# A change to a kernel

A Trainium2 kernel in Tile. Each change is traced through the code before it is run; then its result is given, and at the end why.

## The inputs

From the reference program:

~~~python
D_MODEL = 2048
BATCH = 1
SEQ = 256
DEPTH = 1
ATTN_HEADS = 8
ATTN_HEAD_DIM = 128
ATTN_WIDTH = ATTN_HEADS * ATTN_HEAD_DIM
MOBA_BLOCK = 256
MOBA_TOPK = 3
MOBA_Q_CHUNK = 32
RWKV_HEAD_DIM = 64
RWKV_WIDTH = D_MODEL - ATTN_WIDTH
RWKV_HEADS = RWKV_WIDTH // RWKV_HEAD_DIM
DECAY_LORA = 96
AAA_LORA = 96
GATE_LORA = 256
RWKV_GN_EPS = RWKV_HEAD_DIM * 1e-5
PEER_HEADS = 8
PEER_NKEYS = 128
PEER_EXPERTS = PEER_NKEYS * PEER_NKEYS
PEER_DKEY = 256
PEER_HALF = PEER_DKEY // 2
PEER_TOPK = 16
PEER_TOK_CHUNK = 128
RMS_EPS = 1e-6
NEG = -1e30
RWKV_COLS = 3 * RWKV_WIDTH + DECAY_LORA + AAA_LORA + GATE_LORA
IN_COLS = 3 * ATTN_WIDTH + RWKV_COLS
kernel_name = "hymba_moba_rwkv7_peer_block"
_drawn_inputs = setup_inputs
def setup_inputs(seed: int = 0) -> dict:
    key = jax.random.key(seed)
    ks = jax.random.split(key, 22)
    f32 = jnp.float32
    nrm = lambda kk, shape, sc: jax.random.normal(kk, shape, f32) * sc
    L = DEPTH
    return {
        'x': nrm(ks[0], (BATCH, SEQ, D_MODEL), 1.0),
        'norm1_g': 1.0 + nrm(ks[1], (L, D_MODEL), 0.02),
        'w_in': nrm(ks[2], (L, D_MODEL, IN_COLS), D_MODEL ** -0.5),
        'rwkv_mu': jax.random.uniform(ks[3], (L, RWKV_COLS), f32),
        'rwkv_w0': jnp.tile(jnp.linspace(-6.0, -1.0, RWKV_HEAD_DIM, dtype=f32), RWKV_HEADS)[None]
                   + nrm(ks[4], (L, RWKV_WIDTH), 0.1),
        'rwkv_w2': nrm(ks[5], (L, DECAY_LORA, RWKV_WIDTH), 0.1 * DECAY_LORA ** -0.5),
        'rwkv_a0': nrm(ks[6], (L, RWKV_WIDTH), 0.5),
        'rwkv_a2': nrm(ks[7], (L, AAA_LORA, RWKV_WIDTH), AAA_LORA ** -0.5),
        'rwkv_g2': nrm(ks[8], (L, GATE_LORA, RWKV_WIDTH), GATE_LORA ** -0.5),
        'rwkv_k_k': 0.85 + nrm(ks[9], (L, RWKV_WIDTH), 0.02),
        'rwkv_k_a': 1.0 + nrm(ks[10], (L, RWKV_WIDTH), 0.02),
        'rwkv_r_k': nrm(ks[11], (L, RWKV_HEADS, RWKV_HEAD_DIM), 0.1),
        'rwkv_ln_g': 1.0 + nrm(ks[12], (L, RWKV_WIDTH), 0.02),
        'rwkv_ln_b': nrm(ks[13], (L, RWKV_WIDTH), 0.02),
        'w_out': nrm(ks[14], (L, ATTN_WIDTH + RWKV_WIDTH, D_MODEL), D_MODEL ** -0.5),
        'norm2_g': 1.0 + nrm(ks[15], (L, D_MODEL), 0.02),
        'peer_wq': nrm(ks[16], (L, D_MODEL, PEER_HEADS * PEER_DKEY), D_MODEL ** -0.5),
        'peer_sub_keys': nrm(ks[17], (L, PEER_HEADS, 2, PEER_NKEYS, PEER_HALF), PEER_HALF ** -0.5),
        'peer_u': nrm(ks[18], (L, PEER_EXPERTS, D_MODEL), D_MODEL ** -0.5),
        'peer_v': nrm(ks[19], (L, PEER_EXPERTS, D_MODEL), PEER_HEADS ** -0.5),
        'final_g': 1.0 + nrm(ks[20], (D_MODEL,), 0.02),
    }
def setup_inputs(seed=0):
    import zlib
    import numpy as np
    out = dict(_drawn_inputs(seed))
    spreads = {}
    factors = {'rwkv_w2': 7.986,
     'rwkv_k_k': 43.116,
     'rwkv_k_a': 3.342,
     'rwkv_ln_g': 9.62,
     'rwkv_ln_b': 17.092,
     'final_g': 23.649,
     'norm2_g': 10.425}
    for name, (base, spread) in spreads.items():
        noise = np.random.default_rng([zlib.crc32(name.encode()), seed]).standard_normal(out[name].shape)
        drawn = base * np.exp(spread * noise) if base else spread * noise
        out[name] = __import__('jax').numpy.asarray(drawn.astype(out[name].dtype))
    for name, factor in factors.items():
        out[name] = (out[name] * factor).astype(out[name].dtype)
    return out
~~~

## The kernel

This version passes the check below. Parts that the changes do not touch are left out, as marked.

~~~python
import math
from contextlib import ExitStack
import numpy as np
import concourse.bass as bass
import concourse.tile as tile
from concourse import mybir
from concourse._compat import with_exitstack
F32 = mybir.dt.float32
F32R = mybir.dt.float32r
BF16 = mybir.dt.bfloat16
I32 = mybir.dt.int32
U32 = mybir.dt.uint32
AF = mybir.ActivationFunctionType
ALU = mybir.AluOpType
AX = mybir.AxisListType
PSUM = bass.MemoryType.PSUM
DRAM = bass.MemoryType.DRAM
P = 128
S = 256
D = 2048
KT = D // P
HK = KT // 2
AH = 8
RJ = 8
CH = 64
NC = S // CH
LOR = 96
EPS = 1e-6
GN_EPS = 64 * 1e-5
CDEC = math.exp(-0.5)
NKEY = 128
TOPK = 16
NEXP = NKEY * NKEY
BIG = -1e30
C_N1, C_N2, C_NF = 0, 16, 32
C_MR, C_MK, C_MV, C_MW, C_MA, C_MG = 48, 56, 64, 72, 73, 74
C_W0, C_A0, C_KK, C_KA, C_RK, C_LG, C_LB = 76, 84, 92, 100, 108, 116, 124
NCOL = 132
K_ID, K_BO, K_ONE = 0, 128, 256
K_MSK = 384
K_LV = K_MSK + 320
K_M1T = K_LV + 6 * 128
K_HM = K_M1T + 128
K_RS = K_HM + 128
K_AL = K_RS + NC * (CH + 1)
K_IO = K_AL + 512
K_E = K_IO + 128
K_SU = K_E + 128
NK = K_SU + 128
C0, C1, MID, DN = 28, 28, 52, 2
B1, BM = C0 * 128, (C0 + C1) * 128
BT = BM + 128 * 128
ROW = 257
# ... lines 54 to 59 left out
    same = p[:, None] // 64 == p[None] // 64
# ... lines 61 to 82 left out
def col128(a):
    return np.asarray(a).reshape(-1, P).T
def blocks(w, width):
    n = w.shape[1] // width
    return np.ascontiguousarray(w.reshape(2, HK, P, n, width).transpose(3, 0, 2, 1, 4))
def pack(x, norm1_g, w_in, rwkv_mu, rwkv_w0, rwkv_w2, rwkv_a0, rwkv_a2, rwkv_g2,
         rwkv_k_k, rwkv_k_a, rwkv_r_k, rwkv_ln_g, rwkv_ln_b, w_out, norm2_g,
         peer_wq, peer_sub_keys, peer_u, peer_v, final_g):
    A = lambda a: np.asarray(a)
# ... lines 92 to 106 left out
    return {
        "x": np.ascontiguousarray(A(x)[0].reshape(S, KT, P).transpose(2, 1, 0)),
        "cols": cols,
        "consts": consts(),
        "w_lora": blocks(w[:, o + 3072:o + 3072 + 2 * LOR], LOR),
        "w_gate": blocks(w[:, o + 3072 + 2 * LOR:], P),
        "w_rkv": blocks(np.ascontiguousarray(rw.reshape(D, 3, RJ, P).transpose(0, 2, 1, 3)).reshape(D, -1), P),
        "w_qkv": blocks(np.ascontiguousarray(w[:, :o].reshape(D, 3, AH, P).transpose(0, 2, 1, 3)).reshape(D, -1), P),
        "w2": np.ascontiguousarray(A(rwkv_w2)[0]),
        "a2": np.ascontiguousarray(A(rwkv_a2)[0]),
# ... lines 117 to 119 left out
        "w_out": np.ascontiguousarray(A(w_out)[0].reshape(KT // 2, 2, P, 4, 512).transpose(3, 0, 2, 1, 4)),
        "wq": blocks(A(peer_wq)[0], P),
        "sk": np.ascontiguousarray(A(peer_sub_keys)[0].transpose(3, 0, 1, 2).reshape(P, 16, NKEY)),
        "u": np.ascontiguousarray(u.reshape(NKEY, NKEY, 2, HK, P).transpose(1, 2, 4, 3, 0)),
        "v": np.ascontiguousarray(A(peer_v)[0].reshape(NKEY, NKEY, D)),
    }
_INS = ["x", "cols", "consts", "w_lora", "w_gate", "w_rkv", "w_qkv", "w2", "a2", "g2",
        "x_rows", "final_g", "w_out", "wq", "sk", "u", "v"]
@with_exitstack
def block_kernel(ctx: ExitStack, tc: tile.TileContext, x, cols, consts, w_lora, w_gate, w_rkv, w_qkv,
                 w2, a2, g2, x_rows, final_g, w_out, wq, sk, u, v, out, dbg=None, stage=9):
    nc = tc.nc
    dbg = dbg or {}
    T = S
    BW = 8 * S
    SYNC = mybir.DependencyInfo(mybir.DependencyClass.Sync, mybir.DependencyReason.DATA)
    cp = ctx.enter_context(tc.tile_pool(name="cp", bufs=1))
    dp = ctx.enter_context(tc.tile_pool(name="dp", bufs=1, space=DRAM))
    raws = ctx.enter_context(tc.tile_pool(name="raws", bufs=3))
    spl = ctx.enter_context(tc.tile_pool(name="spl", bufs=2))
    mp = ctx.enter_context(tc.tile_pool(name="mp", bufs=1))
    gate_d = dp.tile([P, KT, BW], F32, name="gate_d")
    rows_d = dp.tile([BT + NEXP, ROW], F32, name="rows_d")
    h_d = dp.tile([S, D], F32, name="h_d")
    def cc(base, j=0):
        return cs[:, base + j:base + j + 1]
# ... lines 146 to 148 left out
    ORDER = [("r", 0), ("r", 1)] + [x for j in range(2, RJ) for x in (("r", j), ("a", j - 2))] + [("a", AH - 2), ("a", AH - 1)]
    blocks_ = [(w_gate, m) for m in range(2)]
    for what, n in ORDER:
        blocks_ += [((w_rkv if what == "r" else w_qkv), 3 * n + i) for i in range(3)]
    halves += [(w[m, i].rearrange("p k c -> p (k c)"), HK * P) for w, m in blocks_ for i in range(2)]
    KP = (4, 5, 6, 7, 0, 1, 2, 3)
# ... lines 155 to 160 left out
    def prefetch():
# ... lines 162 to 165 left out
        raw = raws.tile([P, HK * P], F32, tag="raw", name="raw")
# ... lines 167 to 170 left out
        else:
            hi = pool.tile([P, HK * P], F32R, tag="whi", name="whi")
            lo = pool.tile([P, HK * P], F32R, tag="wlo", name="wlo")
# ... lines 174 to 176 left out
    def half():
        while len(state["ready"]) < 2 and state["next"] < len(halves):
            prefetch()
        return state["ready"].pop(0)
    def gemm_half(ps, width, xh, xl, kts, first, last):
        hi, lo = half()
        for k, kt in enumerate(kts):
            a, b = hi[:, k * width:(k + 1) * width], lo[:, k * width:(k + 1) * width]
            nc.tensor.matmul(ps, a, xh(kt), start=first and k == 0, stop=False)
            nc.tensor.matmul(ps, a, xl(kt), start=False, stop=False)
            state["mm"] = nc.tensor.matmul(ps, b, xh(kt), start=False, stop=last and k == HK - 1)
            if k % 4 == 3:
                yield
    def together(pss, width, xh, xl):
        for i in range(2):
            for ps in pss:
                yield from gemm_half(ps, width, xh, xl, range(i * HK, (i + 1) * HK), i == 0, i == 1)
    def gemm(ps, width, xh, xl):
        for i in range(2):
            yield from gemm_half(ps, width, xh, xl, range(i * HK, (i + 1) * HK), i == 0, i == 1)
    def gemm_wide(ps, xk):
        for i in range(2):
            hi, lo = half()
            for k in range(HK):
                x_ = xk(i * HK + k)
                nc.tensor.matmul(ps.rearrange("p z t -> p (z t)"), hi[:, k * P:(k + 1) * P],
                                 x_.rearrange("p z t -> p (z t)"), start=i + k == 0, stop=False, skip_group_check=True)
                state["mm"] = nc.tensor.matmul(ps[:, 0, :], lo[:, k * P:(k + 1) * P], x_[:, 0, :], start=False,
                                               stop=i == 1 and k == HK - 1, skip_group_check=True)
                if k % 4 == 3:
                    yield
    def split(hi, lo, src):
        nc.scalar.activation(hi, src, AF.Copy)
        nc.vector.tensor_tensor(lo, src, hi.bitcast(F32), op=ALU.subtract)
    def split_scaled(hi, lo, src, col):
        nc.scalar.activation(hi, src, AF.Copy, scale=col)
        nc.vector.scalar_tensor_tensor(lo, src, col, hi.bitcast(F32), op0=ALU.mult, op1=ALU.subtract)
    TW = NC * (CH + 1)
    XB = 2
    RING = {"x": 4, "e": 12, "n": 6, "r": 3, "k": 3, "v": 3, "y": 2, "b": 2}
    def tmp(name, ring="e"):
        return w1.tile([P, TW], F32, tag="t" + ring, bufs=RING[ring], name=name)
    eps_t = cp.tile([P, 1], F32, name="eps_t")
    nc.vector.memset(eps_t, EPS)
    warm1 = cp.tile([P, 1], F32, name="warm1")
    nc.scalar.activation(warm1, eps_t, AF.Sqrt)
    cs = cp.tile([P, NCOL], F32, name="cs")
    nc.sync.dma_start(cs, cols)
    xT = mp.tile([P, KT, S], F32, tag="mh", name="xT")
    ml = mp.tile([P, KT, S], F32R, tag="ml", name="ml")
# ... lines 227 to 232 left out
    kb = cp.tile([P, 384], F32, name="kb")
    ident, bones, ones = kb[:, 0:128], kb[:, 128:256], kb[:, 256:384]
    xps = ExitStack()
    xp = xps.enter_context(tc.tile_pool(name="xp", bufs=1))
    ph1 = ExitStack()
    p1 = ph1.enter_context(tc.tile_pool(name="p1", bufs=1))
    w1 = ph1.enter_context(tc.tile_pool(name="w1", bufs=1))
    pps = ExitStack()
    pp = pps.enter_context(tc.tile_pool(name="pp", bufs=1, space=PSUM))
    BANKS = {"gm": 2, "mm": 1, "pw": 1, "px": 1, "pc": 1, "ch": 2}
    def bank(tag, shape=None):
        return pp.tile(shape or [P, S], F32, tag=tag, bufs=BANKS[tag], name="ps_" + tag)
    xh = xp.tile([P, KT, S], F32R, tag="xh", name="xh")
    xl = xp.tile([P, KT, S], F32R, tag="xl", name="xl")
    xhk, xlk = (lambda kt: xh[:, kt, :]), (lambda kt: xl[:, kt, :])
    rstd1 = p1.tile([P, S], F32, name="rstd1")
    for kt in range(KT):
        split_scaled(xh[:, kt, :], xl[:, kt, :], xT[:, kt, :], cc(C_N1, kt))
    def spread(dst, sums, make):
        ps = bank("mm")
        for t in range(2):
            r_ = make([P, 2])
            nc.vector.tensor_reduce(r_[:, 0:1], sums[t], axis=AX.X, op=ALU.add)
            nc.scalar.activation(r_[:, 0:1], r_[:, 0:1], AF.Sqrt, scale=1.0 / D, bias=eps_t)
            nc.vector.reciprocal(r_[:, 1:2], r_[:, 0:1])
            dg = make([P, P])
            nc.vector.tensor_scalar(dg, ident, r_[:, 1:2], None, op0=ALU.mult)
            yield
            nc.tensor.matmul(ps[:, t * P:(t + 1) * P], ones, dg, start=(t == 0), stop=(t == 1), skip_group_check=True)
        nc.scalar.activation(dst, ps, AF.Copy)
    for kt in range(KT):
        sq = rstd1 if kt == 0 else tmp("sq1")[:, :S]
        nc.gpsimd.tensor_tensor(sq, xT[:, kt, :], xT[:, kt, :], op=ALU.mult)
        if kt:
            nc.gpsimd.tensor_tensor(rstd1, rstd1, sq, op=ALU.add)
    def first_norm():
        ps = bank("mm")
        with tc.issue_after(state["mm"].ins):
            nc.tensor.matmul(ps, ones, rstd1, start=True, stop=True)
        sd1 = tmp("sd1", "x")[:, :S]
        nc.scalar.activation(sd1, ps, AF.Sqrt, scale=1.0 / D, bias=eps_t)
        nc.vector.reciprocal(rstd1, sd1)
    mh = mp.tile([P, KT, S], F32R, tag="mh", name="mh")
    kr = p1.tile([P, NK - 384], F32, name="kr")
    def kc(base, n):
        return kr[:, base - 384:base - 384 + n]
    bo64 = p1.tile([P, P], F32, name="bo64")
    gneps = p1.tile([P, 1], F32, name="gneps")
    nc.vector.memset(gneps, GN_EPS)
    lor = p1.tile([P, 4, S], F32, name="lor")
    zt = p1.tile([P, ROW], F32, name="zt")
    nc.gpsimd.memset(zt, 0.0)
    wms = [p1.tile([P, NC, P], F32, name=f"wm{i}") for i in range(1, 6)]
    for w in wms:
        nc.gpsimd.memset(w, 0.0)
    W = lambda name, shape, bufs=1: w1.tile(shape, F32, tag=name, bufs=bufs, name=name)
    def c4(t):
        return t.rearrange("p (c t) -> p c t", c=NC)
# ... lines 291 to 296 left out
    def bd(dst, src):
        nc.gpsimd.tensor_tensor(dst.rearrange("p c (h t) -> p c h t", h=2),
                                src.unsqueeze(2).to_broadcast([P, NC, 2, CH]), hm4, op=ALU.mult)
    def mixed(ps, width, mucol, dst):
        ext = tmp("ext", "x")[:, :S + 1]
        nc.gpsimd.memset(ext[:width, 0:1], 0.0)
        nc.vector.tensor_tensor(ext[:width, 1:], ps[:width], rstd1[:width], op=ALU.mult)
        df = tmp("df", "x")[:, :S]
        nc.gpsimd.tensor_tensor(df[:width], ext[:width, :S], ext[:width, 1:], op=ALU.subtract)
        nc.vector.scalar_tensor_tensor(dst, df[:width], mucol[:width], ext[:width, 1:], op0=ALU.mult, op1=ALU.add)
    def rwkv(j, r, k, vv):
        cols_j = slice(j * P, (j + 1) * P)
        while tokens["e"] < 1:
            yield
        tokens["e"] -= 1
        l2 = W("l2", [P, 2, P], 2)
        nc.gpsimd.dma_start(l2[:LOR, 0, :], w2[:, cols_j])
        nc.gpsimd.dma_start(l2[:LOR, 1, :], a2[:, cols_j])
        ps = bank("mm")
        nc.tensor.matmul(ps, l2[:LOR, 0, :], lor[:LOR, 0, :], start=True, stop=True)
        sg = tmp("sg").rearrange("p (c t) -> p c t", c=NC)
        nc.gpsimd.memset(sg[:, :, 0:1], 0.0)
        nc.scalar.activation(sg[:, :, 1:], c4(ps), AF.Sigmoid, bias=cc(C_W0, j))
        yield
# ... lines 321 to 350 left out
        nc.vector.scalar_tensor_tensor(k2, am, 1.0, k, op0=ALU.add, op1=ALU.mult)
        while tokens["m"] < 1:
            yield
        tokens["m"] -= 1
# ... lines 355 to 386 left out
        M = W("M", [P, NC, 320], 2)
# ... lines 388 to 398 left out
        XT = W("XT", [P, NC, 128], 2)
# ... lines 400 to 411 left out
        for i in range(1, 6):
            n = 1 << i
            nblk = P // (2 * n)
            lo_ = lambda t: t.rearrange("p c (b z i) -> p c b z i", z=2, i=n)[:, :, :, 0, :]
            hi_ = lambda t: t.rearrange("p c (b z i) -> p c b z i", z=2, i=n)[:, :, :, 1, :]
            o4 = lambda t: t.rearrange("p c (b i) -> p c b i", i=n)
            wm = wms[i - 1]
            X = W("X", [P, NC, 128], XB)
            nc.vector.transpose(X.rearrange("p c s -> p (c s)"), XT.rearrange("p c s -> p (c s)"))
            pw = bank("pw", [P, NC, CH])
            for c in range(NC):
                nc.tensor.matmul(o4(pw)[:, c], M[:, c, 0:128], lo_(X)[:, c], start=(c == 0), stop=(c == NC - 1),
                                 skip_group_check=True)
            nc.vector.tensor_tensor(lo_(wm), o4(pw), lo_(lv(i).unsqueeze(1)).to_broadcast([P, NC, nblk, n]), op=ALU.mult)
            yield
            px = bank("px", [P, NC, CH])
# ... lines 428 to 433 left out
        Z = None
        for c in range(NC):
            pr = bank("ch", [P, 128])
            if Z is not None:
                nc.tensor.matmul(pr, Z, ar[:, c, :], start=True, stop=False)
            nc.tensor.matmul(pr, tm[2][:, c, :], M[:, c, 192:320], start=Z is None, stop=True)
            rb = W("rb", [P, 2, CH], 3)
# ... lines 441 to 454 left out
            if c < NC - 1:
                pz = bank("ch", [P, 128])
                nc.tensor.matmul(pz, tm[1][:, c, :], tm[2][:, c, :], start=True, stop=False)
                nc.tensor.matmul(pz, tm[0][:, c, :], sa, start=False, stop=True)
                f = fc[:, c, :]
                Zn = W("Z", [P, 128], 3)
                if Z is None:
                    nc.vector.tensor_scalar(Zn, pz, f, None, op0=ALU.mult)
                else:
                    zf = W("zf", [P, 128], 3)
                    nc.scalar.activation(zf, Z, AF.Copy, scale=f)
                    nc.vector.scalar_tensor_tensor(Zn, pz, f, zf, op0=ALU.mult, op1=ALU.add)
                Z = Zn
# ... lines 468 to 475 left out
        gg = W("gg", [P, 2, P], 2)
        nc.gpsimd.dma_start(gg, g2[:, :, cols_j])
        d2 = tmp("d2", "n")[:, :S]
        nc.scalar.activation(d2, dy, AF.Square)
# ... lines 480 to 491 left out
        ps = bank("mm")
        nc.tensor.matmul(ps, gg[:, 0, :], lor[:, 2, :], start=True, stop=False)
        nc.tensor.matmul(ps, gg[:, 1, :], lor[:, 3, :], start=False, stop=True)
        og = tmp("og", "n")[:, :S]
        nc.vector.tensor_tensor(og, o, ps, op=ALU.mult)
# ... lines 497 to 501 left out
    def attn(h, qkv):
        scale = P ** -0.5
        slope = 2.0 ** (-(h + 1.0))
        while tokens["m"] < 1:
            yield
        tokens["m"] -= 1
        R = W("M", [P, NC, 320], 2).rearrange("p a b -> p (a b)")
# ... lines 509 to 538 left out
        po = bank("mm")
        nc.tensor.matmul(po, vt[:, 0, :], pT[:, 0, :], start=True, stop=False)
        nc.tensor.matmul(po[:, P:], vt[:, 1, :], pT[:, 1, P:], start=False, stop=True)
        split(mh[:, h, :], ml[:, h, :], po)
        if "at" in dbg:
            at = tmp("at", "n")[:, :S]
            nc.scalar.activation(at, po, AF.Copy)
            nc.sync.dma_start(dbg["at"][:, h, :], at)
        tokens["m"] += 1
        yield
    live = []
# ... lines 550 to 552 left out
    def clear(n):
        for _ in range(n):
            i = len(zero)
            if i < BT // P // 8:
                zero.append(nc.sync.dma_start(gv[:, 8 * i:8 * i + 8, :], zt.unsqueeze(1).to_broadcast([P, 8, ROW])))
    def products():
        pss = [bank(b, [P, S]) for b in ("pw", "px")]
        for n, _ in enumerate(together([ps[:LOR] for ps in pss], LOR, xhk, xlk)):
# ... lines 561 to 567 left out
        for n, _ in enumerate(gemm(psg[1], P, xhk, xlk)):
# ... lines 569 to 589 left out
        def head(h):
            got = []
            for i in range(3):
                ps = bank("gm")
                yield from gemm(ps, P, xhk, xlk)
                dst = tmp("qkv"[i] + "a", "rkv"[i])[:, :S]
                nc.vector.tensor_tensor(dst, ps, rstd1, op=ALU.mult)
                got.append(dst)
            live.append(attn(h, got))
            clear(1)
        for k, (what, n) in enumerate(ORDER):
            while len(live) > 4:
                step_all()
            if what == "a":
                state["pools"] = [spl]
            yield from (pair if what == "r" else head)(n)
    def step_all(most=4):
        for g in list(live[:most]):
            if next(g, 0) == 0:
                live.remove(g)
    def deal(main):
        for _ in main:
            step_all()
    deal(products())
    def output():
        for m in range(4):
            pss = [bank("gm" if m % 2 == 0 else ("pw", "px")[t], [P, 512]) for t in range(2)]
            for n, kp in enumerate(KP):
                if m == 0 and n == 4:
                    yield "attention"
                hi, lo = half()
                for q in range(2):
                    kt = 2 * kp + q
                    for t in range(2):
                        ts_ = slice(t * P, (t + 1) * P)
                        first, last = n == 0 and q == 0, n == 7 and q == 1
                        wh, wl = hi[:, q * 512:(q + 1) * 512], lo[:, q * 512:(q + 1) * 512]
                        nc.tensor.matmul(pss[t], mh[:, kt, ts_], wh, start=first, stop=False)
                        nc.tensor.matmul(pss[t], mh[:, kt, ts_], wl, start=False, stop=False)
                        nc.tensor.matmul(pss[t], ml[:, kt, ts_], wh, start=False, stop=last)
                    yield
            yield m, pss
    while any(g.__name__ == "rwkv" for g in live):
        step_all()
    outs = output()
    for got in outs:
        if got == "attention":
            break
        step_all()
    while live:
        step_all()
    ph1.close()
# ... lines 642 to 645 left out
    ap_ = ctx.enter_context(tc.tile_pool(name="ap", bufs=16))
    spl3 = ctx.enter_context(tc.tile_pool(name="spl3", bufs=1))
    state["pools"] = [spl, spl, spl3]
    sps = ExitStack()
    sp = sps.enter_context(tc.tile_pool(name="sp", bufs=1))
    def big(name, dt=F32, shape=None):
        t = ap_.tile([P, BW], dt, tag="A", name=name)
        if shape is None:
            return t
        n = shape[0] * shape[1]
        return t[:, :n].rearrange("p (a b) -> p a b", a=shape[0])
    def chunked(name, n, width, dt=F32):
        per = BW // width
        tiles = [big(f"{name}{i}", dt, (min(per, n - i * per), width)) for i in range(-(-n // per))]
        return lambda k: tiles[k // per][:, k % per, :]
    def small(name, dt=F32):
        return sp.tile([P, S], dt, tag="s", bufs=4, name=name)
# ... lines 663 to 668 left out
    ssq = sp.tile([P, 2, 4], F32, name="ssq")
    def turned(m):
        for kk in range(4 * m, 4 * m + 4):
            ps = bank("mm")
            for t in range(2):
                nc.tensor.transpose(ps[:, t * P:(t + 1) * P], ht[t][:, kk * P:(kk + 1) * P], ident)
            nc.scalar.activation(hg(kk), ps, AF.Copy, scale=cc(C_N2, kk))
            split(yhk(kk), ylk(kk), hg(kk))
            yield
    for got in outs:
# ... lines 679 to 683 left out
        for t in range(2):
            nc.vector.tensor_tensor(ht[t][:, cs_], ht[t][:, cs_], pss[t], op=ALU.add)
            nc.scalar.activation(jk[:, t * 512:(t + 1) * 512], ht[t][:, cs_], AF.Square, accum_out=ssq[:, t, m:m + 1])
            nc.gpsimd.dma_start(h_d[t * P:(t + 1) * P, cs_], ht[t][:, cs_])
        live.append(turned(m))
    while live:
        step_all()
    if "h" in dbg:
# ... lines 692 to 697 left out
    rstd2 = sp.tile([P, S], F32, name="rstd2")
    live.append(spread(rstd2, [ssq[:, t, :] for t in range(2)], lambda sh: small("sp2")[:, :sh[1]]))
    iota = sp.tile([P, P], F32, name="iota")
    nc.sync.dma_start(iota, consts[:, K_IO:K_IO + P])
    nx = [mp.tile([P, HK, 2, S], F32R, tag=tag, name="nx") for tag in ("mh", "ml")]
    nk = lambda kt: nx[kt // HK][:, kt % HK]
    sck = [chunked(f"sc{t}", 16, NKEY) for t in range(2)]
    def scores(b, ps):
        skb = sp.tile([P, NKEY], F32, tag="skb", bufs=2, name="skb")
        nc.gpsimd.dma_start(skb, sk[:, b, :])
        qt = small("qt")
        nc.vector.tensor_tensor(qt, ps, rstd2, op=ALU.mult)
# ... lines 710 to 721 left out
    def top16(vals, idx, src, scratch):
        nc.vector.max(out=vals[:, 0:8], in_=src)
        nc.vector.max_index(out=idx[:, 0:8], in_max=vals[:, 0:8], in_values=src)
        nc.vector.match_replace(out=scratch, in_to_replace=vals[:, 0:8], in_values=src, imm_value=-3.0e38)
        nc.vector.max(out=vals[:, 8:16], in_=scratch)
        nc.vector.max_index(out=idx[:, 8:16], in_max=vals[:, 8:16], in_values=scratch)
    chosen = {}
    b4 = [P, 4, 16, 16]
    tks = [big(f"topk{t}") for t in range(2)]
    sv_of = lambda t: tks[t][:, 0:256].rearrange("p (a k) -> p a k", a=16)
    si_of = lambda t: tks[t][:, 256:512].bitcast(U32).rearrange("p (a k) -> p a k", a=16)
    def firsts():
        for b in range(16):
            for t in (1, 0):
                while scored["n"] <= b:
                    yield 0
                scr = small("scr")
                top16(sv_of(t)[:, b, :], si_of(t)[:, b, :], sck[t](b), scr[:, :NKEY])
                yield 1.6
    scored, finding = {"n": 0}, firsts()
    def queries():
        for b in range(16):
            ps = bank("gm")
            yield from gemm(ps, P, yhk, ylk)
            live.append(scores(b, ps))
    credit = 0.0
    for _ in queries():
        step_all()
        credit = min(credit + 0.3, 2.0)
        if credit > 0:
            credit -= next(finding, 0)
    while live:
        step_all()
    def choose(t):
        tk, sv, si = tks[t], sv_of(t), si_of(t)
        sif = tk[:, 512:768].rearrange("p (a k) -> p a k", a=16)
        m = lambda i: tk[:, 768 + i * P:768 + (i + 1) * P].rearrange("p (h k) -> p h k", h=8)
        best, bi, e, kx, kf = m(0), m(1).bitcast(U32), m(2), m(3).bitcast(U32), m(4)
        pk = big("pick")
        pick, tr = (pk[:, 384 * i:384 * i + 384].rearrange("p (a b) -> p a b", a=3) for i in range(2))
        m3 = lambda i: pick[:, i, :].rearrange("p (h k) -> p h k", h=8)
        nc.vector.tensor_copy(sif, si)
        sv4 = sv.rearrange("p (h z) k -> p h z k", z=2)
        sif4 = sif.rearrange("p (h z) k -> p h z k", z=2)
        oh = big("oh")[:, 0:1024].rearrange("p (h s k) -> p h s k", h=4, s=16)
        for h in range(0, 8, 4):
            nc.vector.tensor_tensor(oh, sv4[:, h:h + 4, 0, :].unsqueeze(3).to_broadcast(b4),
                                    sv4[:, h:h + 4, 1, :].unsqueeze(2).to_broadcast(b4), op=ALU.add)
            yield 1.2
            for q in range(4):
                scr = small("scr")
                top16(best[:, h + q, :], bi[:, h + q, :], oh[:, q].rearrange("p a b -> p (a b)"), scr)
                yield 2.2
        nc.vector.tensor_tensor(e, best, best[:, :, 0:1].to_broadcast([P, 8, 16]), op=ALU.subtract)
        nc.scalar.activation(e, e, AF.Exp)
        sm = sp.tile([P, 8, 1], F32, tag="sm", bufs=2, name="sm")
        yield 0.3
        nc.vector.tensor_reduce(sm, e, axis=AX.X, op=ALU.add)
        nc.vector.reciprocal(sm, sm)
        nc.vector.tensor_tensor(m3(2), e, sm.to_broadcast([P, 8, 16]), op=ALU.mult)
        yield 0.7
        for z in (1, 0):
            if z == 0:
                nc.vector.tensor_scalar(kx, bi, 4, None, op0=ALU.logical_shift_right)
            else:
                nc.vector.tensor_scalar(kx, bi, 15, None, op0=ALU.bitwise_and)
            nc.vector.tensor_copy(kf, kx)
            for h in range(0, 8, 4):
                hs = slice(h, h + 4)
                nc.vector.tensor_tensor(oh, kf[:, hs].unsqueeze(3).to_broadcast(b4),
                                        iota[:, 0:16].unsqueeze(1).unsqueeze(1).to_broadcast(b4), op=ALU.is_equal)
                yield 1.2
                nc.vector.tensor_tensor(oh, oh, sif4[:, hs, z, :].unsqueeze(2).to_broadcast(b4), op=ALU.mult)
                yield 1.2
                nc.vector.tensor_reduce(m3(z)[:, hs], oh, axis=AX.X, op=ALU.add)
                yield 1.2
        pt = bank("mm", [P, 3, P])
        for i in range(3):
            nc.tensor.transpose(pt[:, i, :], pick[:, i, :], ident)
        yield 0.3
        nc.scalar.activation(tr, pt, AF.Copy)
        chosen[t] = tr
        yield 0.1
    NB = 4
    act = [sp.tile([P, P], F32, name=f"act{t}") for t in range(2)]
    def table(t):
        while t not in chosen:
            yield 0
        tr = chosen[t]
        b3 = [P, NB, P]
        col = lambda i, n: tr[:, i, n:n + NB].unsqueeze(2).to_broadcast(b3)
        row = iota.unsqueeze(1).to_broadcast(b3)
        made = {}
        def marks(n):
            ob = big("ob")
            o1, o2, og = (ob[:, i * NB * P:(i + 1) * NB * P].rearrange("p (n k) -> p n k", n=NB) for i in range(3))
            nc.vector.tensor_tensor(o2, row, col(1, n), op=ALU.is_equal)
            yield 0.78
            nc.vector.tensor_tensor(o1, row, col(0, n), op=ALU.is_equal)
            made[n] = o1, o2, og
            yield 0.78
        def weighted(n, i):
            _, o2, og = made[n]
            nc.scalar.activation(og[:, i, :], o2[:, i, :], AF.Copy, scale=tr[:, 2, n + i:n + i + 1])
        def sums(q, gc):
            nc.sync.dma_start(gate_d[:, t * 8 + q, :], gc.rearrange("p a t b -> p (a t b)"))
            w = big("mt")[:, 0:1024].rearrange("p (a t b) -> p a t b", t=8, b=8)
            nc.gpsimd.tensor_tensor(w, gc[:, :, 0:8], gc[:, :, 8:16], op=ALU.add)
            for k in (4, 2):
                nc.gpsimd.tensor_tensor(w[:, :, 0:k], w[:, :, 0:k], w[:, :, k:2 * k], op=ALU.add)
            a_ = act[t].rearrange("p (a b) -> p a b", b=8)
            if q:
                nc.gpsimd.tensor_tensor(w[:, :, 0], w[:, :, 0], w[:, :, 1], op=ALU.add)
                nc.gpsimd.tensor_tensor(a_, a_, w[:, :, 0], op=ALU.add)
            else:
                nc.gpsimd.tensor_tensor(a_, w[:, :, 0], w[:, :, 1], op=ALU.add)
        gcs, late = {}, []
        def product(n):
            o1, _, og = made.pop(n)
            ps = bank(("pw", "px")[n // NB % 2], [P, NB, P])
            for i in range(NB):
                nc.tensor.matmul(ps[:, i, :], o1[:, i, :], og[:, i, :], start=True, stop=True, skip_group_check=True)
                if i % 2:
                    yield 0.02
            late.append((ps, n))
        def taken():
            ps, n = late.pop(0)
            q, k = n // 16, n % 16
            if q not in gcs:
                gcs[q] = big(f"gc{q % 2}").rearrange("p (a t b) -> p a t b", t=16, b=8)
            nc.scalar.activation(gcs[q][:, :, k:k + NB].rearrange("p a t b -> p t a b"),
                                 ps.rearrange("p t (a b) -> p t a b", b=8), AF.Copy)
            if k == 16 - NB:
                sums(q, gcs.pop(q))
        for n in range(0, P + 2 * NB, NB):
            if n < P:
                yield from marks(n)
            if NB <= n <= P:
                for i in range(NB):
                    weighted(n - NB, i)
                yield 0.02
            if late:
                taken()
                yield 0.02
            if 2 * NB <= n:
                yield from product(n - 2 * NB)
        while late:
            taken()
            yield 0.02
        chosen[t, "table"] = True
    place = cp.tile([P, P], I32, name="place")
    eint = sp.tile([P, P], I32, name="eint")
    nblk = cp.tile([P, 1], I32, name="nblk")
    def places():
        while not ((0, "table") in chosen and (1, "table") in chosen):
            yield 0
        V = nc.vector
        wk, we = big("wk"), big("we")
        nc.sync.dma_start(we[:, 0:256], consts[:, K_E:K_E + 256])
        enum, upper = we[:, 0:128], we[:, 128:256]
        f = lambda i: wk[:, i * P:(i + 1) * P]
        m = [f(0), f(1)]
        alone, sums, rank, inside = [f(2), f(3)], [f(4), f(5), f(6)], [f(7), f(8), f(9)], [f(10), f(11)]
        both, mid, pos, tmp_ = f(12), f(13), f(14), f(15)
        tot = sp.tile([P, 4], F32, name="tot")
        off = sp.tile([P, 4], F32, name="off")
        for t in range(2):
            V.tensor_scalar(m[t], act[t], 0.0, None, op0=ALU.is_gt)
            V.memset(m[t][:, NKEY - DN:], 0.0)
        V.tensor_tensor(both, m[0], m[1], op=ALU.mult)
        yield 0.8
        for t in range(2):
            V.tensor_tensor(alone[t], m[t], both, op=ALU.subtract)
            V.tensor_tensor_scan(sums[t], ones, alone[t], 0.0, op0=ALU.mult, op1=ALU.add)
            V.tensor_copy(tot[:, t:t + 1], sums[t][:, P - 1:P])
            yield 0.9
        def ranks(cols):
            a, n = cols
            ps = bank("pc", [P, 2, 4])
            nc.tensor.matmul(ps[:, 0, 0:n], upper, tot[:, a:a + n], start=True, stop=True, skip_group_check=True)
            nc.tensor.matmul(ps[:, 1, 0:n], ones, tot[:, a:a + n], start=True, stop=True, skip_group_check=True)
            return ps
        ps = ranks((0, 2))
        yield 0.3
        V.tensor_copy(off[:, 0:2], ps[:, 0, 0:2])
        V.tensor_tensor(mid, m[0], m[1], op=ALU.max)
        V.scalar_tensor_tensor(pos, mid, -1.0, enum, op0=ALU.mult, op1=ALU.mult)
        V.scalar_tensor_tensor(tmp_, mid, -float(BT), pos, op0=ALU.mult, op1=ALU.add)
        V.scalar_tensor_tensor(pos, enum, float(BT), tmp_, op0=ALU.add, op1=ALU.add)
        yield 1.2
        for t, n, base in ((0, C0, 0), (1, C1, B1)):
            V.scalar_tensor_tensor(rank[t], sums[t], off[:, t:t + 1], alone[t], op0=ALU.add, op1=ALU.subtract)
            V.scalar_tensor_tensor(inside[t], rank[t], float(n * P), alone[t], op0=ALU.is_lt, op1=ALU.mult)
            V.tensor_tensor(mid, mid, inside[t], op=ALU.subtract)
            V.scalar_tensor_tensor(tmp_, rank[t], float(base), inside[t], op0=ALU.add, op1=ALU.mult)
            V.tensor_tensor(pos, pos, tmp_, op=ALU.add)
            yield 2.6
        V.tensor_tensor_scan(sums[2], ones, mid, 0.0, op0=ALU.mult, op1=ALU.add)
        V.tensor_copy(tot[:, 2:3], sums[2][:, P - 1:P])
        ps = ranks((2, 1))
        yield 0.5
        V.tensor_copy(off[:, 2:4], ps[:, :, 0])
        V.scalar_tensor_tensor(rank[2], sums[2], off[:, 2:3], mid, op0=ALU.add, op1=ALU.subtract)
        V.scalar_tensor_tensor(tmp_, rank[2], float(BM), mid, op0=ALU.add, op1=ALU.mult)
        V.tensor_tensor(pos, pos, tmp_, op=ALU.add)
        V.tensor_copy(place, pos)
        V.tensor_scalar(off[:, 3:4], off[:, 3:4], 127.0, None, op0=ALU.add)
        V.tensor_copy(nblk, off[:, 3:4])
        V.tensor_scalar(nblk, nblk, 7, None, op0=ALU.logical_shift_right)
        V.tensor_copy(eint, enum)
        chosen["places"] = True
        yield 2
    As, gts, done = [], {}, []
    hid = {"n": 0}
    def gates_of(g):
        if g not in gts and g < NKEY // 8:
            gts[g] = big(f"gt{g % 2}").rearrange("p (q t) -> p q t", q=KT)
            nc.gpsimd.dma_start(gts[g], gate_d[:, :, g * P:(g + 1) * P])
        return gts.get(g)
    rows = {}
    def gated(i2, eng=nc.gpsimd):
        if i2 % 7 == 0:
            rows[0] = big("at")
            n = min(7, NKEY - i2)
            eng.tensor_copy(rows[0][:, 0:n * ROW].rearrange("p (n c) -> p n c", c=ROW)[:, :, T].bitcast(I32),
                                  eint[:, i2:i2 + n])
        g = gates_of(i2 // 8)
        if i2 % 8 == 1:
            gates_of(i2 // 8 + 1)
            gts.pop(i2 // 8 - 1, None)
        at = rows[0][:, i2 % 7 * ROW:(i2 % 7 + 1) * ROW]
        k = i2 % 8
        eng.tensor_tensor(at[:, 0:T].rearrange("p (q t) -> p q t", q=KT),
                          As[i2 // 8][:, k, :].rearrange("p (q t) -> p q t", q=KT),
                          g.rearrange("p q (t b) -> p q t b", b=8)[:, :, :, k], op=ALU.mult)
        return at
    def scatter():
        while "places" not in chosen:
            yield 0
        gates_of(0)
        yield 0
        for i2 in range(NKEY - DN):
            while hid["n"] <= i2:
                yield 0
            at = gated(i2)
            s_ = nc.gpsimd.indirect_dma_start(
                out=rows_d, out_offset=bass.IndirectOffsetOnAxis(ap=place[:, i2:i2 + 1], axis=0),
                in_=at, in_offset=None)
            for z_ in done:
                tc.declare_no_dep(s_.ins, z_.ins, reason="other rows")
            for z_ in zero:
                tc.add_manual_dep(s_.ins, z_.ins.name, SYNC, reason="zeros first")
            done.append(s_)
            yield 2.6
    summed = []
    def gelu():
        part, dst, i2 = summed.pop()
        state["gelu"] = nc.scalar.activation(dst, part, AF.Gelu)
        hid["n"] = i2 + 1
    def hidden():
        for i2 in range(NKEY):
            if i2 % 8 == 0:
                As.append(big(f"A{i2 // 8}").rearrange("p (e t) -> p e t", e=8))
            ps = bank("gm", [P, 2, S])
            wide = gemm_wide(ps, nk)
            next(wide)
            if summed:
                gelu()
            yield
            yield from wide
            part = small("part")
            nc.scalar.activation(part, ps[:, 1, :], AF.Copy)
            nc.vector.tensor_tensor(part, part, ps[:, 0, :], op=ALU.add)
            summed.append((part, As[-1][:, i2 % 8, :], i2))
        gelu()
    def both_choices():
        yield from finding
        for t in (1, 0):
            yield from choose(t)
    def tables():
        for t in (1, 0):
            yield from table(t)
        yield from places()
    STEP = 1.44
    beside = [[both_choices(), 0.55, 0.0], [tables(), 0.38, 0.0], [scatter(), 1.0, 0.0]]
    def run(b, most=None):
        while b[2] > 0 and (most is None or most > 0):
            c = next(b[0], None)
            if c is None:
                b[1], b[2] = 0, 0
                return
            b[2] -= c
            if c == 0:
                b[2] = min(b[2], 0)
                return
    for n, _ in enumerate(hidden()):
        for b in beside:
            b[2] = min(b[2] + STEP * b[1], 2 * STEP)
            run(b)
    for b in beside:
        for _ in b[0]:
            pass
    vf = v.rearrange("a b d -> (a b) d")
    acc = [None] * 8
    for b, tag in zip((0, 1, 4, 5, 2, 3, 6, 7), ("mm", "pw", "px", "pc", "ch", "ch", "gm", "gm")):
        acc[b] = bank(tag, [P, 512])
    u_end = state["dve"]
    sps.close()
    vp = ctx.enter_context(tc.tile_pool(name="vp", bufs=1))
    def halves_of(at):
        ah = vp.tile([P, T], F32R, tag="ah", bufs=3, name="ah")
        al_ = vp.tile([P, T], F32R, tag="al_", bufs=3, name="al_")
        split(ah, al_, at)
        return ah, al_
    def products_of(t, q, ah, al_, vh, vl, first, end):
        ps, ts_ = acc[t * 4 + q], slice(t * P, (t + 1) * P)
        nc.tensor.matmul(ps, ah[:, ts_], vh, start=first, stop=False, skip_group_check=True)
        nc.tensor.matmul(ps, ah[:, ts_], vl, start=False, stop=False, skip_group_check=True)
        nc.tensor.matmul(ps, al_[:, ts_], vh, start=False, stop=end, skip_group_check=True)
    def rows_at(row, k=0):
        if k % 7 == 0:
            rows[1] = big("ag")
        ag = rows[1][:, k % 7 * ROW:(k % 7 + 1) * ROW]
        rd = nc.sync.dma_start(ag, rows_d[row:row + P, :] if isinstance(row, int) else rows_d[bass.ds(row, P), :])
        return ag, rd
    def gather(ag):
        raw = big("vraw")
        nc.gpsimd.indirect_dma_start(out=raw, out_offset=None, in_=vf,
                                     in_offset=bass.IndirectOffsetOnAxis(ap=ag[:, T:ROW].bitcast(I32), axis=0))
        return raw
    def divided(ag, raw):
        ah, al_ = halves_of(ag[:, 0:T])
        hi, lo = big("vhi", F32R), big("vlo", F32R)
        split(hi, lo, raw)
        return ah, al_, hi, lo
    def block(tiles, ah, al_, hi, lo, end):
        for t in tiles:
            for q in range(4):
                sl = slice(q * 512, (q + 1) * 512)
                products_of(t, q, ah, al_, hi[:, sl], lo[:, sl], False, end)
    for i2 in range(NKEY - DN, NKEY):
        with tc.issue_after(state["gelu"].ins), tc.issue_after(u_end.ins):
            ah, al_ = halves_of(gated(i2, nc.vector)[:, 0:T])
        for i in range(2):
            hi, lo = half()
            for t in range(2):
                for q in range(2):
                    sl = slice(q * 512, (q + 1) * 512)
                    products_of(t, i * 2 + q, ah, al_, hi[:, sl], lo[:, sl], i2 == NKEY - DN, False)
    order = []
    for i in range(max(C0, C1, -(-MID // 2))):
        for n, row, tiles in ((2 * i, BM, (0, 1)), (i, 0, (0,)), (2 * i + 1, BM, (0, 1))):
            if n < {BM: MID, 0: C0}[row]:
                order.append((row + n * P, tiles))
        if i >= 4:
            order.append((B1 + (i - 4) * P, (1,))) if i - 4 < C1 else None
    order += [(B1 + n * P, (1,)) for n in range(max(0, max(C0, C1, -(-MID // 2)) - 4), C1)]
    assert len(order) == len(set(order)) == C0 + C1 + MID
    ends = {t: max(k for k, (_, ts) in enumerate(order) if t in ts) for t in range(2)}
    read, raws_, cut = [], [], []
    for k in range(len(order) + 5):
        if k < len(order):
            ag, rd = rows_at(order[k][0], k)
            if k < 6:
                for s_ in done:
                    tc.add_manual_dep(rd.ins, s_.ins.name, SYNC, reason="rows")
            read.append(ag)
        if 1 <= k <= len(order):
            raws_.append(gather(read[k - 1]))
        if 3 <= k < len(order) + 3:
            cut.append(divided(read[k - 3], raws_[k - 3]))
        if k == 12:
            warm = vp.tile([P, 1], F32, name="warm")
            nc.scalar.activation(warm, eps_t, AF.Sqrt)
        if k >= 5:
            j = k - 5
            for t in order[j][1]:
                block((t,), *cut[j], ends[t] == j)
    count = nc.values_load(nblk[0:1, 0:1], min_val=0, max_val=128,
                           skip_runtime_bounds_check_because="a count of at most 16384 experts in blocks of 128")
    with tc.For_i(MID, count, 1) as i:
        ag, _ = rows_at(i * P + BM)
        block((0, 1), *divided(ag, gather(ag)), True)
    gf = mp.tile([P, D], F32, tag="ml", name="gf")
    nc.gpsimd.dma_start(gf, final_g.rearrange("(o d) -> o d", o=1).to_broadcast([P, D]))
    yr = mp.tile([P, 2, D], F32, tag="mh", name="yr")
    nc.sync.dma_start(yr, h_d.rearrange("(t p) d -> p t d", p=P))
    ss3 = vp.tile([P, 2, 4], F32, name="ss3")
    zs = [big(f"z{t}") for t in range(2)]
    def last(t):
        r3 = vp.tile([P, 2], F32, tag="r3", bufs=2, name="r3")
        nc.vector.tensor_reduce(r3[:, 0:1], ss3[:, t, :], axis=AX.X, op=ALU.add)
        nc.scalar.activation(r3[:, 0:1], r3[:, 0:1], AF.Sqrt, scale=1.0 / D, bias=eps_t)
        nc.vector.reciprocal(r3[:, 1:2], r3[:, 0:1])
        for m in (0, 2, 1, 3):
            sl = slice(m * 512, (m + 1) * 512)
            if m < 2:
                nc.scalar.activation(yr[:, t, sl], zs[t][:, sl], AF.Copy, scale=r3[:, 1:2])
            else:
                nc.vector.tensor_scalar(yr[:, t, sl], zs[t][:, sl], r3[:, 1:2], None, op0=ALU.mult)
            nc.sync.dma_start(out[t * P:(t + 1) * P, sl], yr[:, t, sl])
    def times_g(t, m, eng):
        sl = slice(m * 512, (m + 1) * 512)
        eng.tensor_tensor(zs[t][:, sl], yr[:, t, sl], gf[:, sl], op=ALU.mult)
    for t in range(2):
        for m in range(4):
            yc = yr[:, t, m * 512:(m + 1) * 512]
            nc.vector.tensor_tensor(yc, yc, acc[t * 4 + m], op=ALU.add)
            sq = big("sq3")[:, :512]
            nc.scalar.activation(sq, yc, AF.Square, accum_out=ss3[:, t, m:m + 1])
            if m < 3:
                times_g(t, m, nc.vector if m == 1 else nc.gpsimd)
        times_g(t, 3, nc.vector)
        last(t)
    pps.close()
def kernel(**inputs):
    import concourse.bacc as _bacc
    import concourse.tile as _tile
    from concourse.bass_utils import run_bass_kernel_spmd as _run
    packed = pack(**inputs)
    nc = _bacc.Bacc("TRN2", target_bir_lowering=False, num_devices=1)
    arrays, args = {}, []
    for name in _INS:
        a = packed[name]
        arrays[f"in_{name}_dram"] = a
        args.append(nc.dram_tensor(f"in_{name}_dram", a.shape, mybir.dt.from_np(a.dtype), kind="ExternalInput").ap())
    out = nc.dram_tensor("out_0_dram", (S, D), F32, kind="ExternalOutput").ap()
    with _tile.TileContext(nc) as tc:
        block_kernel(tc, *args, out)
    r = _run(nc, [arrays], core_ids=[0])
    o = np.asarray(r.results[0]["out_0_dram"])
    return o.reshape(1, S, D)
~~~

## The check

Each version is built for the chip and then run in the instruction-level simulator with its race detector on. The run must end, and the outputs must be finite and agree with the reference within bounds. A version can fail by a data race, a semaphore race, a deadlock, NaN or inf, wrong values, a read of memory that it has not written, or a refusal by the build. The simulator fills memory that was never written with NaN and refuses most reads of bytes that still belong to an earlier tile. Tile gives a tile its slot at its first write; tiles of one tag take their slots in the order in which the code first writes them, while other ready work may be reordered; a deadlock over slots is found when the kernel is built.

## Change 1, to the kernel above

~~~diff
--- before.py
+++ after.py
@@ -805,7 +805,7 @@
     NB = 4
     act = [sp.tile([P, P], F32, name=f"act{t}") for t in range(2)]
     def table(t):
-        while t not in chosen:
+        while 0 not in chosen or 1 not in chosen:
             yield 0
         tr = chosen[t]
         b3 = [P, NB, P]
@@ -943,7 +943,7 @@
         if i2 % 7 == 0:
             rows[0] = big("at")
             n = min(7, NKEY - i2)
-            eng.tensor_copy(rows[0][:, 0:n * ROW].rearrange("p (n c) -> p n c", c=ROW)[:, :, T].bitcast(I32),
+            nc.gpsimd.tensor_copy(rows[0][:, 0:n * ROW].rearrange("p (n c) -> p n c", c=ROW)[:, :, T].bitcast(I32),
                                   eint[:, i2:i2 + n])
         g = gates_of(i2 // 8)
         if i2 % 8 == 1:
@@ -963,7 +963,7 @@
         for i2 in range(NKEY - DN):
             while hid["n"] <= i2:
                 yield 0
-            at = gated(i2)
+            at = gated(i2, nc.gpsimd if i2 % 2 else nc.vector)
             s_ = nc.gpsimd.indirect_dma_start(
                 out=rows_d, out_offset=bass.IndirectOffsetOnAxis(ap=place[:, i2:i2 + 1], axis=0),
                 in_=at, in_offset=None)
@@ -972,7 +972,7 @@
             for z_ in zero:
                 tc.add_manual_dep(s_.ins, z_.ins.name, SYNC, reason="zeros first")
             done.append(s_)
-            yield 2.6
+            yield 2.3
     summed = []
     def gelu():
         part, dst, i2 = summed.pop()
@@ -1003,7 +1003,7 @@
             yield from table(t)
         yield from places()
     STEP = 1.44
-    beside = [[both_choices(), 0.55, 0.0], [tables(), 0.38, 0.0], [scatter(), 1.0, 0.0]]
+    beside = [[both_choices(), 0.6, 0.0], [tables(), 0.45, 0.0], [scatter(), 1.0, 0.0]]
     def run(b, most=None):
         while b[2] > 0 and (most is None or most > 0):
             c = next(b[0], None)
@@ -1093,15 +1093,18 @@
         if k == 12:
             warm = vp.tile([P, 1], F32, name="warm")
             nc.scalar.activation(warm, eps_t, AF.Sqrt)
+        if k == 40:
+            count = nc.values_load(nblk[0:1, 0:1], min_val=0, max_val=128,
+                                   skip_runtime_bounds_check_because="a count of at most 16384 experts in blocks of 128")
+            with tc.For_i(MID, count, 1) as i:
+                rows[2] = rows[1]
+                ag, _ = rows_at(i * P + BM)
+                rows[1] = rows[2]
+                block((0, 1), *divided(ag, gather(ag)), False)
         if k >= 5:
             j = k - 5
             for t in order[j][1]:
                 block((t,), *cut[j], ends[t] == j)
-    count = nc.values_load(nblk[0:1, 0:1], min_val=0, max_val=128,
-                           skip_runtime_bounds_check_because="a count of at most 16384 experts in blocks of 128")
-    with tc.For_i(MID, count, 1) as i:
-        ag, _ = rows_at(i * P + BM)
-        block((0, 1), *divided(ag, gather(ag)), True)
     gf = mp.tile([P, D], F32, tag="ml", name="gf")
     nc.gpsimd.dma_start(gf, final_g.rearrange("(o d) -> o d", o=1).to_broadcast([P, D]))
     yr = mp.tile([P, 2, D], F32, tag="mh", name="yr")
~~~

### Trace

1. Hunks in order.
 - `table(t)`: waits for both entries of `chosen`. This moves the first `ob`/`gc`/`mt` tiles of tag "A" (16 slots).
 - `gated`: the index copy into column T of `at` is always on gpsimd. It reads `eint`.
 - `scatter`: even `i2` multiplies on vector, odd on gpsimd. It touches `at`, `As`, `gt`.
 - The scatter cost goes from 2.6 to 2.3.
 - `beside` rates: 0.55 to 0.6 and 0.38 to 0.45.
 - The runtime loop moves from after the static blocks to k == 40, before `block` of that trip, with `end` False. It touches tag "A", tags "ah" and "al_" (bufs=3), `rows[1]`, `rows[2]`, `nblk` and the eight `acc` banks.

2. Wait in `table`. Does it stall for ever? `both_choices` runs `choose(1)` then `choose(0)`, each ending in `chosen[t] = tr`, and neither reads anything from `table`. The wait yields 0, and the drain at the end runs `beside` in order, choices first. The generators always progress.

3. Tag "A" pressure from the new timing. `hidden` yields 4 times per `i2` (one explicit, three left in `wide`), so 512 yields. `firsts` costs 32 * 1.6 = 51.2, of which about 20 is spent during `queries`, leaving about 31. One `choose` costs about 35.8.
 - Before: 0.792 per yield, `chosen[1]` near yield 85, `chosen[0]` near 130. Tables cost about 52.5 each at 0.547 per yield and end near 277; places are known near 295.
 - After: 0.864 per yield, both chosen near 119. Tables run at 0.648 per yield and end near 281; places are known near 296.
 Near yield 281, `i2` is 70, so A0..A8 are live (9), with one pick, three `ob` (n, n-4, n-8) and one filling `gc`: 14. A `gc` or `mt` that only awaits its own DMA or sums can drain. At 296 it is ten A tiles, `wk`, `we`, then one `at` and two `gt`. The total stays within 16 on these estimates.

4. `gated` copy on gpsimd. Operands are SBUF I32 in and a bitcast I32 view out, with no PSUM, legal for GpSimd. In `scatter`, `at` is read by `indirect_dma_start`, which Tile makes wait on both the copy and the multiply, since both write the tile. Row 0 of each group of seven may now be written by vector while gpsimd writes column T: different bytes, and both are tracked.

5. The same copy at i2 = 126 (126 % 7 == 0) now runs on gpsimd after `sps.close()`. Can a `vp` tile overwrite `eint` first? `ah` and `al_` take 6 * 1 KiB at the start of the reused region. In the printed lines `eint` is created after `ssq`, `rstd2` (1 KiB), `iota` (0.5), "skb" (1), "s" (4) and `act` (1), over 7 KiB in, if placement follows creation. Also, a tile's release depends on all its accessors, and this copy is traced before the first `ah`. A layout left out could change the offset; the column written here is not read afterwards, because `halves_of` takes only `[:, 0:T]`.

6. `issue_after(state["gelu"].ins)` and `issue_after(u_end.ins)` only add edges on the engine of their own instruction, so the gpsimd copy simply gets none. Its data dependency on `eint` is still tracked.

7. Alternating multiply. VectorE reads `As[i2 // 8][:, k, :]` and a stepped view of `g`, both SBUF F32 starting at partition 0, output SBUF: legal, and the inputs share a quadrant. `g` is filled by a gpsimd DMA whose completion Tile awaits. The port contention that the Trainium skill's SBUF page describes costs time only. Closed.

8. Loop at k == 40: PSUM. Eight `acc` banks were opened at i2 = 126 with `first` true; the loop uses `first` False, so it adds. Stop flags come at `ends[t] == j`, later than j = 35. By the PSUM page the last flag does nothing on the chip and order within the sum is free. Values would agree: rows from MID on are covered once.

9. `rows[1]`. At k = 40, `rows[1]` is the tile made at k = 35, holding rows 35..41. It is saved in `rows[2]`; `rows_at(..., 0)` makes a new one, then it is restored, so k = 41 writes at offset 6 of the right tile. `nblk` is in `cp`, written in `places`, drained earlier. `nblk` and the name `count` are both ready.

10. Tag "A" across the loop. Entering at k = 40: the row tile for 35..41, `vraw` 38 and 39, and `hi`/`lo` of cuts 35, 36, 37 (six): nine live. The body wants `ag`, `vraw`, `vhi`, `vlo`: thirteen of 16. Room exists.

11. Tags "ah" and "al_" across the loop. `halves_of` takes `vp.tile([P, T], F32R, tag="ah", bufs=3, ...)`. Which are live?
 - k = 3: divided(0). k = 4: divided(1). k = 5: divided(2), then block for j = 0. Three live at the peak.
 - k = 39: divided(36), then block for j = 34, which is the last reader of `ah` 34.
 - k = 40: `cut.append(divided(read[37], ...))` runs first. The `ah` tiles of 35, 36 and 37 are written and fill all three slots.
 - Then the loop body calls `divided(ag, gather(ag))`, whose `halves_of` asks for a fourth `ah` and a fourth `al_`.
 - The last reader of 35 is `block((t,), *cut[j], ...)` with j = 35, below the loop. 36 and 37 are read at k = 41 and 42.
 In the old place, after k = 112, every `cut` had been consumed and the three slots were free. The pipeline uses its ring exactly, with no spare.

12. Could block 35 run ahead of the loop and free a slot? It is ready on data grounds, and loose work may be reordered within straight code. But it is traced after `with tc.For_i(MID, count, 1)`, a runtime loop with a branch and an all-engine barrier at its back edge; its matmuls likely stay behind the loop. So the body's first write of `ah` needs a release that depends on matmuls after the loop, and these need the loop to be finished. The cycle exists whatever `count` is at run time, because slots are given while building. `al_` has the same cycle.

13. End of the k loop: j = 36 and later need nothing from the loop, and the tail (`yr`, `gf`, `last`) reads `acc` after all blocks. No further fault found.

14. Weighing. Hunks 1 to 5 close, with the copy after `sps.close()` the least certain. The moved loop asks for a fourth tile of a three-slot tag while the three holders are last read below it; this holds on every schedule and precedes any run. The forecast is a deadlock over slots reported during the build. The only way out would be a scheduler that moves block 35 above a runtime loop, which is unlikely.

Verdict before the run: it deadlocks (chance of passing: 6 in 100).

### Result

The version deadlocked.

~~~text
DeadlockException: Deadlock detected!
Tile ah_17647 (needed by I-17629, BassTileLoopBlock from kernel.py::1099) is waiting for a slot of tag 'ah' (without tag= or offset=, a tile's tag is its name) of pool 'vp' (bufs=3); all of that tag's slots are held by ah_17552, ah_17577, ah_17614.
If the tiles on a line above must be live at the same time, raise bufs= for their tag or give some of them another tag.
  line 1152, in kernel: with _tile.TileContext(nc) as tc:
~~~

## Trying a fix

Steps 11 and 12 found it: the holders `ah_17552`, `ah_17577` and `ah_17614` fit cuts 35 to 37, and `ah_17647` is the loop's fourth. A repair must free a slot before the loop. Placing it below block 35 does so for `ah` and `al_`, without memory.

~~~diff
--- before.py
+++ after.py
@@ -1094,4 +1094,8 @@
             warm = vp.tile([P, 1], F32, name="warm")
             nc.scalar.activation(warm, eps_t, AF.Sqrt)
+        if k >= 5:
+            j = k - 5
+            for t in order[j][1]:
+                block((t,), *cut[j], ends[t] == j)
         if k == 40:
             count = nc.values_load(nblk[0:1, 0:1], min_val=0, max_val=128,
@@ -1102,8 +1106,4 @@
                 rows[1] = rows[2]
                 block((0, 1), *divided(ag, gather(ag)), False)
-        if k >= 5:
-            j = k - 5
-            for t in order[j][1]:
-                block((t,), *cut[j], ends[t] == j)
     gf = mp.tile([P, D], F32, tag="ml", name="gf")
     nc.gpsimd.dma_start(gf, final_g.rearrange("(o d) -> o d", o=1).to_broadcast([P, D]))
~~~

With block 35 traced before the loop, only cuts 36 and 37 hold `ah` and `al_`, so the body takes the third slot of each. Tag "A" then holds a row tile, two `vraw` and four halves: seven, plus four for the body, within 16. Sums and `rows[1]` stay right. The risk left is a fault that the build deadlock hid, such as a race from DMAs in flight across the loop or from the alternating engines. A pass is likelier. Chance of passing: 80 in 100.

The patched version passed the check.

The run bears out the cause and shows no second fault in the check; the patched version was not run on a chip. The patch cures the fault and keeps the change's hunks, giving up only the order of block 35 after the loop. "A repair must free a slot before the loop" is too strong: `bufs=4` for both tags in `halves_of` would supply one, if `vp` has room.

## Why change 1 failed

The rule that decides the case comes from `bufs=3` in `halves_of`: a fourth tile of a tag waits for one of three holders, and a loop scheduled as one unit cannot wait for a release that only code ordered after it can bring. Before the change the loop stood after k = 112, when every cut had been consumed, so its body found all three slots free.

On a chip. The build stops while the instructions are being ordered, so no program exists and nothing reaches a chip.

The trace in hindsight. Step 11 and the conclusion of step 12 hold and decided the case. The remark in step 12 that block 35 "is ready on data grounds" is false. Block 35 is for token tile 1 and adds into `acc[4]` to `acc[7]`, and the loop body, traced before it, adds into the same banks, so its writes are ordered after the loop's. Step 13 misses the same order when it says that j = 36 and later "need nothing from the loop": they read no tile of the loop, but they add into banks that it writes. Recounted: 512 yields, 102.6 / 0.864 near 119, 108 blocks with last k = 112, nine live tag "A" tiles plus four.

Step 3 rested on estimates, and step 5 on a layout partly left out. Step 6 took `u_end` to be a vector instruction on an unseen line. The patched version keeps the alternating multiply, the gpsimd copy, the new rates and the loop at k == 40 with `end` False, and it passes, which settles those doubts for the simulator.

To carry over. When a runtime loop is moved into a software-pipelined stretch, count the live tiles of each tag its body allocates, at the exact line of insertion, and check that `bufs` leaves a slot for each tile of the tag that the body allocates, each unused or with its last reader written before the loop.
